# A change to a kernel

A Trainium2 kernel in raw Bass. Each change is traced through the code before it is run; then its result is given, and at the end why.

## The inputs

From the reference program:

~~~python
D_MODEL = 1024
BATCH = 1
SEQ = 256
DEPTH = 2
GRID_W = 64
EPS = 1e-6
Q_BLOCK = 128
ROPE_THETA = 10000.0
NEG_INF = -1e30
N_GROUPS = 4
GROUP_WIDTH = D_MODEL // N_GROUPS
MIX_WIDTH = N_GROUPS * GROUP_WIDTH
D_FF = 256 * ((8 * D_MODEL // 3 + 255) // 256)
NA_HEAD_DIM = 64
NA_HEADS = GROUP_WIDTH // NA_HEAD_DIM
NA_KH = 8
NA_KW = 16
MLA_HEADS = 4
MLA_V = GROUP_WIDTH // MLA_HEADS
MLA_NOPE = 64
MLA_ROPE = 32
MLA_Q_RANK = D_MODEL // 4
MLA_KV_RANK = D_MODEL // 8
DIFF_HEADS = 4
DIFF_V = GROUP_WIDTH // DIFF_HEADS
DIFF_QK = DIFF_V // 2
GQA_HEADS = 4
GQA_KV_HEADS = 2
GQA_DIM = GROUP_WIDTH // GQA_HEADS
T5_BUCKETS = 32
T5_MAX_DIST = 128
A_IN = 3 * NA_HEADS * NA_HEAD_DIM
B_IN = MLA_Q_RANK + MLA_KV_RANK + MLA_ROPE
C_IN = 3 * DIFF_HEADS * DIFF_V
D_IN = (GQA_HEADS + 2 * GQA_KV_HEADS) * GQA_DIM
IN_WIDTH = A_IN + B_IN + C_IN + D_IN
IN_SPLITS = [A_IN, A_IN + B_IN, A_IN + B_IN + C_IN]
DEPTH_2 = 1
HEAD_DIM = 64
RMS_EPS = 1e-6
NEG_INF_2 = -1e30
MOBA_TOPK = 3
def setup_inputs(seed=0):
    out = dict(first_inputs(seed))
    for name, value in second_inputs(seed + 1).items():
        if name != "x":
            out[name + "_2"] = value
    return out
def setup_inputs(seed=0):
    import zlib
    import numpy as np
    out = dict(_drawn_inputs(seed))
    spreads = {}
    factors = {'na_q_norm': 3.113,
     'na_k_norm': 3.04,
     'mla_q_lat_norm': 3.051,
     'mla_q_norm': 3.572,
     'mla_k_norm': 2.885,
     'diff_q_norm': 4.296,
     'diff_k_norm': 3.743,
     'gqa_q_norm': 3.563,
     'gqa_k_norm': 2.885,
     'ffn2_norm': 2.677,
     'pool_scale_2': 2.994,
     'sink_logits_2': 27.181}
    for name, (base, spread) in spreads.items():
        noise = np.random.default_rng([zlib.crc32(name.encode()), seed]).standard_normal(out[name].shape)
        drawn = base * np.exp(spread * noise) if base else spread * noise
        out[name] = __import__('jax').numpy.asarray(drawn.astype(out[name].dtype))
    for name, factor in factors.items():
        out[name] = (out[name] * factor).astype(out[name].dtype)
    return out
~~~

## The kernel

This version passes the check below. Parts that the changes do not touch are left out, as marked.

~~~python
from contextlib import ExitStack
import concourse.bass as bass
from concourse import mybir
F32 = mybir.dt.float32
F32R = mybir.dt.float32r
BF16 = mybir.dt.bfloat16
ALU = mybir.AluOpType
ACT = mybir.ActivationFunctionType
AX_X = mybir.AxisListType.X
P = 128
S = 256
T = S // P
D = 1024
DC = D // P
L = 2
F = 2816
FB = F // 256
GRID = 64
EPS = 1e-6
NEG = -1e30
A0, B0, C0, D0, W1 = 0, 768, 1184, 1952, 2464
IN_BLOCKS = [(0, 256), (256, 256), (512, 256), (768, 256), (1024, 160),
             (1184, 256), (1440, 256), (1696, 256), (1952, 256), (2208, 256)]
AX_, AZ, BQ, BK, BZ, CQ, CK, CV, CZ, GATE = 0, 512, 1024, 1536, 1792, 2304, 2816, 3328, 3840, 4352
PAX, PBQ, PBK, PBV, PCQ, PCK, PCV = 0, 512, 1024, 1152, 0, 1280, 1792
PW = W1
RING = 3
SLOT = 2048
# ... lines 29 to 35 stand in the diff
         ("proj", 6), ("norm", "C"), ("soft", 0), ("soft", 1), ("proj", 2), ("probs", 0), ("latent_up", 0),
         ("prep", "C"), ("probs", 1), ("pv", 0), ("norm", "B"), ("turn", "C"), ("pv", 1), ("score", 2),
# ... lines 38 to 41 left out
         ("probs", 6), ("prep", "yA"), ("norm", "yB"), ("probs", 7), ("pv", 6), ("pv", 7), ("norm", "yC"),
         ("yturn", "A"), ("score", 8), ("score", 9), ("soft", 8), ("prep", "yB"), ("prep", "yC"),
# ... lines 44 to 49 stand in the diff
MIX_SLOTS = [step for step in ORDER if step[0] in ("proj", "latent_up", "wout")]
SLOT_OF = {step: MIX_AT + n for n, step in enumerate(MIX_SLOTS)}
UP_AT = SLOT_OF[("latent_up", 0)]
ROOTS = [step[1] for step in ORDER if step[0] == "norm"]
STAT = {"A": (2, 16), "B": (18, 16), "C": (34, 32),
# ... lines 55 to 72 left out
HEAD = [0, 2, 1, 3]
TURN_FILLS = {"A": 2, "B": 4, "C": 2, "D": 2, "b": 3, "c": 4}
def number(order, pj0, tr0, fills_pj, fills_tr):
    pj, tr = {}, {}
    for step in order:
        pj[step], tr[step] = pj0, tr0
# ... lines 79 to 87 left out
        return 1 if step[1] in "ABCD" else 2
    return {"latent": 2, "probs": 2, "pool": 2, "mixpool": 2, "xturn": 1}.get(step[0], 0)
def build(nc, a):
    with ExitStack() as ctx:
        def sb(name, shape, dt=F32):
            return ctx.enter_context(nc.sbuf_tensor(name, shape, dt))
        def sem(name):
            return ctx.enter_context(nc.semaphore(name))
# ... lines 96 to 101 left out
        proj = sb("proj", [P, T, PW])
        up_buf = sb("up_buf", [P, 2048])
        qkT = [sb(f"qkT{i}", [P, 8, S]) for i in range(2)]
# ... lines 105 to 108 left out
        pooledT = sb("pooledT", [P, 4, S])
        row = sb("row", [P, NROW])
        cols_buf = sb("cols", [P, L + 1, NCOL])
        gain2 = sb("gain2", [P, L, DC])
        const = sb("const", [P, NCONST])
        stat = sb("stat", [P, 96])
        half = sb("half", [P, 32])
        ones = sb("ones", [P, P])
        smx = sb("smx", [P, 2, 4])
        ssum = sb("ssum", [P, 2, 4])
        sinkx = sb("sinkx", [P, 2, 4])
# ... lines 120 to 130 stand in the diff
        br_hi = act_hi[:].rearrange("p a b s -> p (a b) s")
        br_lo = act_lo[:].rearrange("p a b s -> p (a b) s")
        qk_b = up_buf[:, 0:1536].rearrange("p (t n) -> p t n", t=T)
# ... lines 134 to 138 left out
        na_bias = bias_buf[:, 1536:3072].rearrange("p (h j) -> p h j", h=4)
        zT = bias_buf[:].rearrange("p (b c s) -> p b c s", b=3, c=4)
# ... lines 141 to 147 stand in the diff
        squares = hn[:].rearrange("p t d -> p (t d)")
        squares2 = proj[:, 1, 0:DC * S]
        acc = ctx.enter_context(nc.psum_tensor("acc", [P, 4, 512], F32))
        pj_all = ctx.enter_context(nc.psum_tensor("pj", [P, 2, 2, 256], F32))
        pj = [pj_all[:, i] for i in range(2)]
        tr = [ctx.enter_context(nc.psum_tensor(f"tr{i}", [P, 4, P], F32)) for i in range(2)]
# ... lines 154 to 159 left out
        def score_ps(u):
            return acc[:, 2 * (u % 2):2 * (u % 2) + 2, :].rearrange("p b (h k) -> p (b h) k", h=2)
        def col(l, at, n=1):
            return cols_buf[:, l, at:at + n]
# ... lines 164 to 191 left out
        tables_in = sem("tables_in")
# ... lines 193 to 195 left out
        tr_full, tr_free = [[sem(f"tr_{w}{i}") for i in range(2)] for w in ("full", "free")]
# ... lines 197 to 199 left out
        vec = sem("vec")
# ... lines 201 to 207 left out
        prep_set = sem("prep_set")
        score_full = sem("score_full")
        max_set = sem("max_set")
# ... lines 211 to 213 left out
        y_set = sem("y_set")
# ... lines 215 to 220 left out
        pj_end, tr_end = 0, 0
        for l_ in range(L):
# ... lines 223 to 230 stand in the diff
            return l * len(PREP_SET) + PREP_SET.index(name) + 1
        def ynorm_no(l, name):
# ... lines 233 to 235 left out
        def wait_tr_full(eng, f):
            eng.wait_ge(tr_full[f % 2], f // 2 + 1)
        def wait_tr_done(eng, first, n):
            for f in range(max(first, first + n - 2), first + n):
                eng.wait_ge(tr_free[f % 2], f // 2 + 1)
# ... lines 241 to 254 left out
        for step in ORDER2:
# ... lines 256 to 259 left out
        def _(sp):
# ... lines 261 to 270 left out
            def load(slot_view, src, r, l, i=None):
                sp.wait_ge(lo_set, number_of(r, l, i))
                sp.dma_start(slot_view, src).then_inc(raw_in[r % RING], 16)
# ... lines 274 to 328 left out
        def _(pe):
# ... lines 330 to 422 left out
            def ffn(n, l, base, hv):
# ... lines 424 to 426 left out
                def blocks(pos, b, i, begun=lambda: None, first=False):
# ... lines 428 to 442 left out
            def token_proj(f, r, l, n, between=lambda: None):
                bank = begin_pj(f)
                wv = slot(r, l, None, DC, n)
                for t in range(T):
# ... lines 447 to 449 left out
                    if t == 0:
# ... lines 451 to 459 stand in the diff
                if u >= 2:
                    pe.wait_ge(y_set, u - 1)
                ps = score_ps(u)
# ... lines 463 to 467 left out
            def turn_probs(u, f0, nh, nk, ready=None):
                for m in range(2):
# ... lines 470 to 472 left out
                    heads = range(nh // 2 * m, nh // 2 * (m + 1))
                    for j, (h, kt) in enumerate((h, kt) for h in heads for kt in range(nk)):
                        ins = pe.transpose(bank[:, j, :], probs[u % 2][:, h, kt * P:(kt + 1) * P], ident)
                    ins.then_inc(tr_full[(f0 + m) % 2], 1)
            def weigh(u, f0, nh, nk, v):
                wait_tr_done(pe, f0, 2)
                ps = score_ps(u)
# ... lines 480 to 484 left out
            def pair_blocks(view, c0, n):
                return [[view[:, t, c0 + j * P:c0 + (j + 1) * P] for t in range(T)] for j in range(n)]
            def doubled():
                return [[k_twice[:, t, n * P:(n + 1) * P] for t in range(T)] for n in range(2)]
# ... lines 489 to 503 left out
            for l in range(L):
# ... lines 505 to 508 left out
                for step in ORDER:
# ... lines 510 to 516 left out
                    elif kind == "latent":
                        pe.wait_ge(prep_set, prep_no(l, "latent"))
                        f0 = tr_[step]
# ... lines 520 to 522 left out
                        ins.then_inc(tr_full[f0 % 2], 1)
# ... lines 524 to 526 left out
                        ins.then_inc(tr_full[(f0 + 1) % 2], 1)
                    elif kind == "latent_up":
                        wait_tr_done(pe, tr_[("latent", 0)], 2)
                        pe.wait_ge(lo_set, number_of(UP_AT, l) + RING)
# ... lines 531 to 539 left out
                    elif kind == "turn":
                        pe.wait_ge(prep_set, prep_no(l, k))
                        f0 = tr_[step]
                        if k == "A":
                            turn_blocks(f0, pair_blocks(proj, A0, 4), P)
                        elif k == "B":
                            turn_blocks(f0, [[qk_b[:, t, j * 96:(j + 1) * 96] for t in range(T)] for j in range(8)], 96)
# ... lines 547 to 553 stand in the diff
                            wait_tr_done(pe, tr_[("turn", m)], TURN_FILLS[m])
                        buf = qkT[QKT[m]]
                        tok = slice(t * P, (t + 1) * P)
                        def qk(h):
                            if m == "B":
                                return buf[0:96, h, tok], buf[0:96, 4 + h, :]
# ... lines 560 to 565 stand in the diff
                        scores(u0 + k, T, qk, (1, 3))
                    elif kind == "probs":
                        m, t, hf = UNITS[k]
                        if m == "C":
                            pe.wait_ge(prob_set, 4 * l + sum(u[0] == "C" for u in UNITS[:k + 1]))
# ... lines 571 to 573 left out
                    elif kind == "pv":
                        m, t, hf = UNITS[k]
                        f0 = tr_[("probs", k)]
                        if m != "B" and UNITS[k - 1][0] != m:
                            f = pj_[("proj", {"A": 2, "C": 7, "D": 9}[m])]
                            pe.wait_ge(pj_free[f % 2], f // 2 + 1)
                        def v(h, kt):
                            if m == "B":
                                return v_b[:, kt, h * 64:(h + 1) * 64]
                            c0 = {"A": A0 + 512 + HEAD[h] * 64, "C": C0 + 512 + (hf + 2 * h) * 64,
                                  "D": D0 + 384 + HEAD[h] // 2 * 64}[m]
                            return proj[:, kt, c0:c0 + 64]
                        weigh(u0 + k, f0, 2 if m == "C" else 4, T, v)
                    elif kind == "yturn":
                        pe.wait_ge(ynorm_set, ynorm_no(l, k))
                        c0 = 256 * "ABCD".index(k)
                        turn_blocks(tr_[step], pair_blocks(hn, c0, 2), P)
                    elif kind == "wout":
# ... lines 592 to 596 left out
                        pe.wait_ge(tr_free[f % 2], f // 2 + 1)
# ... lines 598 to 708 left out
        def _(act):
            def look_ahead(r, l, i=None):
                round_slot(r + 2, l, i)
            def round_slot(r, l, i=None, width=None):
# ... lines 713 to 715 left out
                act.activation(w_hi[r % RING][:, 0:w], raw[r % RING][:, 0:w], ACT.Copy).then_inc(hi_set, 1)
            def high_half(hv, k):
                act.activation(hT_hi[:, k, :], xT[:, k, :], ACT.Copy, scale=handover_gain(hv, k)).then_inc(hx_set, 1)
            def square_x(hv):
                if is_final(hv):
                    l = hv // 3 - 1
                    for k in range(DC):
                        act.activation(squares2[:, k * S:(k + 1) * S], xT[:, k, :], ACT.Square,
                                       scale=col(l, K_FINAL + k)).then_inc(sqx_set, 1)
# ... lines 725 to 732 left out
            def copy_rows(hv):
# ... lines 734 to 736 left out
                act.activation(r_row[:, 0:w, :], acc[:, 1, 0:w * S].rearrange("p (w s) -> p w s", w=w),
                               ACT.Copy).then_inc(r_set, 1)
# ... lines 739 to 757 left out
            def gain_out_y(l, f0, gain, pieces):
                for m in pieces:
                    wait_tr_full(act, f0 + m)
                    for c in range(2):
                        ins = act.activation(hT_hi[:, 2 * m + c, :],
# ... lines 763 to 774 stand in the diff
                def wait_evac(fills):
                    for f in fills[-2:]:
                        act.wait_ge(pj_free[f % 2], f // 2 + 1)
                last = root_no(l, name) - 1
                if name in ("latent", "yA", "yB", "yD"):
                    at = STAT[name][0]
                    if name == "latent":
                        wait_evac([pj_[("proj", 3)], pj_[("proj", 4)]])
                        parts = [(proj[:, t, B0 + c0:B0 + c0 + n], 2 * j + t)
                                 for j, (c0, n) in enumerate(((0, 256), (256, 128))) for t in range(T)]
                    else:
                        act.wait_ge(y_set, y0 + max(u for u, m in enumerate(UNITS) if m[0] == name[1]) + 1)
                        c0 = 256 * "ABCD".index(name[1])
# ... lines 788 to 793 left out
                else:
                    if name == "B":
                        wait_evac([pj_[("latent_up", 0)] + j for j in range(4)])
                        act.wait_ge(krope_set, l + 1)
                        src = qk_b
                    elif name == "yC":
                        act.wait_ge(y_set, y0 + max(u for u, m in enumerate(UNITS) if m[0] == "C") + 1)
                        src = hn[:, :, 512:768]
                    else:
                        blocks, c0, n = {"A": ((0, 1), A0, 512), "C": ((5, 6), C0, 512), "D": ((8, 9), D0, 384)}[name]
                        fills = sorted(pj_[("proj", b)] for b in blocks)
                        wait_evac(fills)
                        src = proj[:, :, c0:c0 + n]
# ... lines 807 to 811 left out
            def exps(u, nk, src, scale, before, parts=1):
                for h in range(4):
                    if h % (4 // parts) == 0:
                        act.wait_ge(max_set, before + h * parts // 4 + 1)
                    ins = act.activation(probs[u % 2][:, h, 0:nk * P], src[:, h, 0:nk * P], ACT.Exp,
                                         bias=smx[:, u % 2, h:h + 1], scale=scale,
                                         accum_out=ssum[:, u % 2, h:h + 1])
                    if (h + 1) % (4 // parts) == 0:
                        ins.then_inc(exp_set, 1)
            def probs_out(u, f0, nh, nk):
                for m in range(2):
                    wait_tr_full(act, f0 + m)
                    act.activation(probsT[u % 2][:, nh // 2 * m:nh // 2 * (m + 1), 0:nk, :],
                                   tr[(f0 + m) % 2][:, 0:nh // 2 * nk, :].rearrange("p (h k) q -> p h k q", k=nk),
                                   ACT.Copy).then_inc(tr_free[(f0 + m) % 2], 1)
# ... lines 827 to 833 stand in the diff
            act.wait_ge(col_in, 16)
            for q in range(4):
# ... lines 836 to 839 left out
                act.activation(w_hi[1][:, piece(q)], raw[1][:, piece(q)], ACT.Copy).then_inc(
# ... lines 841 to 843 left out
            act.dma_start(const[:, P:NCONST], a["const"][:, P:NCONST]).then_inc(tables_in, 16)
            for l in range(L):
                u0, pj_, tr_ = l * U, pj1[l], tr1[l]
# ... lines 847 to 849 left out
                act.dma_start(row[:], a["rows"][l:l + 1, :].to_broadcast((P, NROW))).then_inc(row_in, 16)
                ffn(2 * l, l, FFN1_AT, 3 * l)
                act.wait_ge(lam_in, l + 1)
                act.activation(lam[:, 0:2], lam[:, 0:2], ACT.Exp).then_inc(lam_exp, 1)
                look_ahead(FFN1_AT + 32, l)
# ... lines 855 to 865 stand in the diff
                    elif kind == "latent":
                        f0 = tr_[step]
                        for m in range(2):
                            wait_tr_full(act, f0 + m)
                            for c in range(2 - m):
                                g = (K_QLAT + c) if m == 0 else K_KVLAT
                                ins = act.activation(br_hi[:, 2 * m + c, :],
                                                     tr[(f0 + m) % 2][:, 2 * c:2 * c + 2, :].rearrange("p a b -> p (a b)"),
# ... lines 874 to 880 stand in the diff
                            bank = pj[f % 2].rearrange("p a b -> p (a b)")
                            if j < 2:
                                act.activation(qk_b[:, t, 0:384], bank[:, 0:384], ACT.Copy).then_inc(pj_free[f % 2], 1)
                            else:
                                kv = bank.rearrange("p (h d) -> p h d", h=4)
                                act.activation(qk_b[:, t, 384:768].rearrange("p (h d) -> p h d", h=4)[:, :, 0:64],
                                               kv[:, :, 0:64], ACT.Copy)
# ... lines 888 to 911 stand in the diff
                take_over(3 * l + 2)
                ffn(2 * l + 1, l, FFN2_AT, 3 * l + 2)
            act.dma_start(row[:, 0:8], a["sink_logits_2"].to_broadcast((P, 8))).then_inc(row_in, 16)
# ... lines 915 to 924 left out
            for step in ORDER2:
# ... lines 926 to 938 left out
                elif kind == "xturn":
                    wait_tr_full(act, tr2[step])
                    act.activation(x_tok[:, k // 2, 512 * (k % 2):512 * (k % 2) + 512],
                                   tr[tr2[step] % 2][:].rearrange("p a b -> p (a b)"), ACT.Copy
                                   ).then_inc(tr_free[tr2[step] % 2], 1)
# ... lines 944 to 955 left out
                elif kind == "split":
# ... lines 957 to 959 left out
                    act.activation(br_hi, zT[:, k], ACT.Copy).then_inc(bh_set, 1)
# ... lines 961 to 963 left out
                elif kind == "mout":
                    act.wait_ge(merged, 9 + k)
                    act.activation(hT_hi[:, 2 * k:2 * k + 2, :], mT[:, 2 * k:2 * k + 2, :], ACT.Copy).then_inc(bh_set, 1)
# ... lines 967 to 974 left out
        def _(dve):
            count = {}
            bh = [0]
            def step_(ins, s=vec):
                count[s] = count.get(s, 0) + 1
                ins.then_inc(s, 1)
                dve.wait_ge(s, count[s])
# ... lines 982 to 984 left out
            def look_ahead(r, l, i=None):
                rest_of_slot(r + 2, l, i)
# ... lines 987 to 1025 left out
            def means(hv):
                dve.wait_ge(ss_full, hv + 1)
                if is_final(hv):
                    step_(dve.tensor_scalar(xr[:, 2:4], acc[:, 0, 2:4], 1.0 / D, EPS, ALU.mult, ALU.add))
                    step_(dve.tensor_scalar(xr[:, 0:2], acc[:, 0, 0:2], 1.0 / D, None, ALU.mult))
                    dve.scalar_tensor_tensor(xr[:, 0:2], xr[:, 2:4], EPS, xr[:, 0:2], ALU.mult, ALU.add).then_inc(mean_set, 1)
                else:
                    dve.tensor_scalar(xr[:, 0:2], acc[:, 0, 0:2], 1.0 / D, EPS, ALU.mult, ALU.add).then_inc(mean_set, 1)
# ... lines 1034 to 1093 left out
            def groups_of(name):
                src, groups = {"A": (proj[:, :, A0:A0 + 512], 8), "B": (qk_b, 8), "C": (proj[:, :, C0:C0 + 512], 16),
                               "D": (proj[:, :, D0:D0 + 384], 6), "yA": (hn[:, :, 0:256], 1), "yB": (hn[:, :, 256:512], 1),
                               "yC": (hn[:, :, 512:768], 4), "yD": (hn[:, :, 768:1024], 1)}[name]
                width = src.shape[-1] // groups
                at, n = STAT[name]
                st = stat[:, at:at + n].rearrange("p (t g) -> p t g", t=T)
                return src.rearrange("p t (g d) -> p t g d", g=groups), st, groups, width
            def mean_squares(l, name):
                dve.wait_ge(sq_set, root_no(l, name))
                at = STAT[name][0]
# ... lines 1105 to 1108 left out
                _, st, groups, width = groups_of(name)
# ... lines 1110 to 1113 left out
            def normalize(l, name, signal):
                dve.wait_ge(rstd_set, root_no(l, name))
                v, st, groups, width = groups_of(name)
                if name == "yC":
# ... lines 1118 to 1147 stand in the diff
                step_(dve.tensor_tensor(y.rearrange("p (i b d) -> p b i d", i=2, b=2),
                                        score_ps(u)[:, 0, :].rearrange("p (b i d) -> p b i d", b=2, i=2),
                                        ssum[:, u % 2, :].rearrange("p (b i) -> p b i", b=2).unsqueeze(3).to_broadcast((P, 2, 2, 64)),
                                        ALU.mult), y_set)
            def gain_out_y(l, f0, gain, pieces):
                for m in pieces:
# ... lines 1154 to 1160 left out
                    ins.then_inc(tr_free[(f0 + m) % 2], 1)
# ... lines 1162 to 1169 left out
                dve.tensor_tensor(w_lo[1][:, piece(q)], raw[1][:, piece(q)], w_hi[1][:, piece(q)].bitcast(F32),
                                  ALU.subtract).then_inc(first_lo[q] if q < 3 else lo_set, 1)
# ... lines 1172 to 1178 stand in the diff
            for l in range(L):
                u0, pj_, tr_ = l * U, pj1[l], tr1[l]
# ... lines 1181 to 1183 left out
                dve.wait_ge(row_in, l * 16 + 16)
                lp = row[:, R_LAM:R_LAM + 128].rearrange("p (a b d) -> p a b d", a=2, b=2)
# ... lines 1186 to 1201 stand in the diff
                        if k == "latent":
                            dve.wait_ge(rstd_set, root_no(l, k))
                            at = STAT[k][0]
                            for j, (c0, n) in enumerate(((B0, 256), (B0 + 256, 128))):
                                c = proj[:, :, c0:c0 + n]
                                r = stat[:, at + 2 * j:at + 2 * j + 2].unsqueeze(2).to_broadcast((P, T, n))
                                step_(dve.tensor_tensor(c, c, r, ALU.mult), prep_set if j else vec)
# ... lines 1209 to 1222 stand in the diff
                        for m in range(2):
                            f = tr_[step] + m
                            bh[0] += 1
                            dve.wait_ge(bh_set, bh[0])
                            for c in range(2 - m):
                                g = (K_QLAT + c) if m == 0 else K_KVLAT
                                ins = dve.scalar_tensor_tensor(
# ... lines 1230 to 1237 stand in the diff
                        if m == "A":
                            dve.wait_ge(nab_set, l + 1)
                        elif m == "C":
                            dve.wait_ge(t5_bias_in, 16)
                        for h in range(2):
                            dve.wait_ge(score_full, 2 * u + h + 1)
                            two = slice(2 * h, 2 * h + 2)
                            ps, sc, mx = score_ps(u)[:, two, :], probs[u % 2][:, two, :], smx[:, u % 2, two]
                            if m in ("A", "C"):
                                if m == "A":
                                    b = na_bias[:, two, 128 * (1 - t):128 * (1 - t) + 256]
                                else:
                                    b = t5_bias.rearrange("p (i f) j -> p f i j", f=2)[:, hf, :, P * (1 - t):P * (1 - t) + 256]
                                for i in range(2):
# ... lines 1252 to 1265 stand in the diff
                        dve.wait_ge(exp_set, 2 * u + 2)
                        rs = ssum[:, u % 2, :]
# ... lines 1268 to 1277 left out
                    elif kind == "pv":
                        m, t, hf = UNITS[k]
# ... lines 1280 to 1284 left out
                        y = hn[:, t, 256 * g:256 * g + 256]
                        if m == "C":
                            step_(dve.tensor_tensor(y.rearrange("p (i f d) -> p f i d", i=2, f=2)[:, hf],
                                                    o.rearrange("p (i d) -> p i d", i=2),
                                                    ssum[:, u % 2, 0:2].unsqueeze(2).to_broadcast((P, 2, 64)), ALU.mult), y_set)
                        elif m == "B":
                            step_(dve.tensor_tensor(y.rearrange("p (h d) -> p h d", h=4), o.rearrange("p (h d) -> p h d", h=4),
                                                    ssum[:, u % 2, :].unsqueeze(2).to_broadcast((P, 4, 64)), ALU.mult), y_set)
                        else:
                            heads_out(y, u)
                take_over(3 * l + 2, FFN2_AT + 1, l, 1.0)
# ... lines 1296 to 1303 left out
            for step in ORDER2:
# ... lines 1305 to 1324 left out
                elif kind == "gate":
                    f = pj2[step]
                    wait_pj_full(dve, f)
                    dve.tensor_tensor(gate_buf[k % 3], pj[f % 2], both(r_row[:, 0, :]), ALU.mult).then_inc(pj_free[f % 2], 1)
                    dve.wait_ge(pj_free[f % 2], f // 2 + 1)
                    dve.sem_inc(g_set, 1)
                elif kind == "mixpool":
                    for m in range(2):
# ... lines 1333 to 1340 left out
                        ins.then_inc(tr_free[f % 2], 1)
# ... lines 1342 to 1477 left out
    const = np.zeros((P, NCONST), f)
# ... lines 1479 to 1482 left out
    seq, row, col = angles(pos), angles(pos // GRID), angles(pos % GRID)
    def cosines(*angs):
        return np.concatenate([np.concatenate([np.cos(g), np.cos(g)], 1) for g in angs], 1)
    def sines(*angs):
        return np.concatenate([np.concatenate([-np.sin(g), np.sin(g)], 1) for g in angs], 1)
    for at, table in ((I_MC, cosines(seq)), (I_MS, sines(seq)), (I_GC, cosines(row, col)), (I_GS, sines(row, col))):
# ... lines 1489 to 1513 left out
def kernel(**inputs):
# ... lines 1515 to 1522 left out
    def rows(l):
        first = 0.8 - 0.6 * np.exp(-0.3 * l)
        fixed = np.array([first, 1.0 - first], np.float32)
        return np.concatenate([g["na_q_norm"][l], g["na_k_norm"][l], g["mla_q_norm"][l], g["mla_k_norm"][l],
                               g["diff_q_norm"][l], g["diff_k_norm"][l], g["gqa_q_norm"][l], g["gqa_k_norm"][l],
# ... lines 1528 to 1540 stand in the diff
    arrays = {n: np.ascontiguousarray(v) for n, v in arrays.items()}
    aps = {n: nc.dram_tensor("in_" + n, v.shape, mybir.dt.from_np(v.dtype), kind="ExternalInput").ap()
           for n, v in arrays.items()}
    aps["rpb_skewed"] = nc.dram_tensor("rpb_skewed", (L, P, 1536), F32, kind="Internal").ap()
# ... lines 1545 to 1550 left out
~~~

## The check

Each version is built for the chip and then run in the instruction-level simulator with its race detector on. The run must end, and the outputs must be finite and agree with the reference within bounds. A version can fail by a data race, a semaphore race, a deadlock, NaN or inf, wrong values, a read of memory that it has not written, or a refusal by the build. The simulator fills memory that was never written with NaN and refuses most reads of bytes that still belong to an earlier tile. The race detector takes semaphore waits and drains, with what follows from them, as order. Queue order serves between TensorE's matmuls and transposes, except in the row-tile case below; on another engine it does not order a compute instruction's write after an earlier compute instruction's read, whatever the distance. It also counts as data races, when nothing orders them, two engines on one PSUM bank and 32-partition quadrant, reads included; two matmuls from different row tiles of one tiling mode into one bank and quadrant; and two Pool instructions in which different Q7 cores both read or both write the same 16 partitions, the cores being counted from each operand's start partition. A wait on an engine's compute instruction covers its earlier compute instructions. Most reads of SBUF or PSUM bytes last written under another tensor's name are refused, padding included.

## Change 1, to the kernel above

~~~diff
--- before.py
+++ after.py
@@ -29,7 +29,7 @@
 SLOTS = 81
 FFN1_AT, MIX_AT, FFN2_AT = 1, 34, 49
 R_NA, R_MLA, R_DIFF, R_GQA, R_LAM, R_LI, R_1LI, NROW = 0, 128, 320, 384, 512, 640, 641, 642
-K_FFN1, K_MIX, K_FFN2, K_BETA, K_QLAT, K_KVLAT, K_A, K_C, K_FINAL, NCOL = 0, 8, 16, 24, 32, 34, 35, 37, 39, 47
+K_FFN1, K_MIX, K_FFN2, K_BETA, K_QLAT, K_KVLAT, K_A, K_C, K_FINAL, K_B, NCOL = 0, 8, 16, 24, 32, 34, 35, 37, 39, 47, 49
 I_ID, I_MC, I_MS, I_GC, I_GS, I_NA, I_MB, I_MM, NCONST = 0, 128, 192, 256, 384, 512, 576, 832, 1088
 ORDER = [("proj", 0), ("proj", 1), ("norm", "A"), ("proj", 4), ("prep", "A"), ("proj", 3), ("norm", "latent"),
          ("turn", "A"), ("prep", "latent"), ("proj", 5), ("score", 0), ("score", 1), ("latent", 0),
@@ -44,6 +44,9 @@
          ("soft", 9), ("probs", 8), ("probs", 9), ("pv", 8), ("pv", 9), ("yturn", "B"), ("norm", "yD"),
          ("prep", "yD"), ("yturn", "C"), ("wout", "A"), ("wout", "B"), ("yturn", "D"), ("wout", "C"),
          ("wout", "D")]
+ORDER_ACT = [s for step in ORDER for s in ([("ahead", step), step] if step[0] in ("proj", "latent_up", "wout") else [step])]
+ORDER_DVE = [s for step in ORDER for s in ([("ahead", step)] + [step] * (step[0] == "wout") + [("means", 0)] * (step == ORDER[0])
+                                           if step[0] in ("proj", "latent_up", "wout") else [step])]
 UNITS = [("A", 0, 0), ("A", 1, 0), ("C", 0, 0), ("C", 0, 1), ("B", 0, 0), ("B", 1, 0), ("C", 1, 0), ("C", 1, 1),
          ("D", 0, 0), ("D", 1, 0)]
 QKT = {"B": 1, "C": 0, "A": 0, "D": 1}
@@ -120,11 +123,13 @@
         lam = sb("lam", [P, 4])
         xr = sb("xr", [P, 4])
         diag = sb("diag", [P, 4, P])
+        mla_rope = sb("mla_rope", [P, 2, T * 2 * 32])
         r_row = sb("r_row", [P, 2, S])
         raw = [sb(f"raw{i}", [P, SLOT]) for i in range(RING)]
         w_hi = [sb(f"w_hi{i}", [P, SLOT], F32R) for i in range(RING)]
         w_lo = [sb(f"w_lo{i}", [P, SLOT], F32R) for i in range(RING)]
         t5 = qkT[0][0:32, 0:3, :].rearrange("p c s -> p (c s)")
+        gqa_rope = diag[:].rearrange("p a b -> p (a b)").rearrange("p (i n) -> p i n", i=2)
         ident = const[:, I_ID:I_ID + P]
         silu_buf = proj[:, 0, 0:512].rearrange("p (c s) -> p c s", c=2)
         mT = qkT[0]
@@ -141,7 +146,7 @@
         pool_w = probs[0][:].rearrange("p a b -> p (a b)")[:, 0:512].rearrange("p (g d) -> p g d", g=4)
         final_row = hn[:, 0, :]
         square_out = probsT
-        turned = pooledT[:, 2:4, :].rearrange("p a b -> p (a b)")
+        turned = pooledT[:].rearrange("p a b -> p (a b)")
         squares_void = scratch[:, 0:1024].rearrange("p (n d) -> p n d", n=4)
         gate_buf = [scratch[:, i * 512:(i + 1) * 512].rearrange("p (c s) -> p c s", c=2) for i in range(3)]
         x_flat = xT[:].rearrange("p c s -> p (c s)")
@@ -223,8 +228,8 @@
             pj1[l_], tr1[l_], pj_end, tr_end = number(ORDER, pj_end, tr_end, pj_fills, tr_fills)
         pj_stop, tr_stop = [pj_end // L, pj_end], [tr_end // L, tr_end]
         pj2, tr2, _, _ = number(ORDER2, pj_end, tr_end, pj_fills, tr_fills)
-        PREP_SET = [s[1] for s in ORDER if s[0] == "prep" and s[1][0] != "y"]
-        YNORM_SET = [s[1][1] for s in ORDER if s[0] == "prep" and s[1][0] == "y"]
+        PREP_SET = [s[1] for s in ORDER_DVE if s[0] == "prep" and s[1][0] != "y"]
+        YNORM_SET = [s[1][1] for s in ORDER_DVE if s[0] == "prep" and s[1][0] == "y"]
         U = len(UNITS)
         BH = 6
         def prep_no(l, name):
@@ -451,9 +456,9 @@
                         between()
                 ins.then_inc(pj_full[f % 2], 1)
             def turn_blocks(f0, blocks, width):
-                for m in range(len(blocks) // 2):
+                for m in range((len(blocks) + 1) // 2):
                     bank = begin_tr(f0 + m)
-                    for j in range(4):
+                    for j in range(2 * min(2, len(blocks) - 2 * m)):
                         ins = pe.transpose(bank[0:width, j, :], blocks[2 * m + j // 2][j % 2], ident)
                     ins.then_inc(tr_full[(f0 + m) % 2], 1)
             def scores(u, nk, qk, signals):
@@ -547,7 +552,7 @@
                         elif k == "C":
                             turn_blocks(f0, pair_blocks(proj, C0, 4), P)
                         else:
-                            turn_blocks(f0, pair_blocks(proj, D0, 2) + doubled(), P)
+                            turn_blocks(f0, pair_blocks(proj, D0, 3), P)
                     elif kind == "score":
                         m, t, hf = UNITS[k]
                         if k == 0 or UNITS[k - 1][0] != m:
@@ -560,6 +565,9 @@
                             if m == "C":
                                 part = slice(64 * hf + 32 * (h // 2), 64 * hf + 32 * (h // 2) + 32)
                                 return buf[part, h % 2, tok], buf[part, 2 + h % 2, :]
+                            if m == "D":
+                                part = slice(64 * (h % 2), 64 * (h % 2) + 64)
+                                return buf[part, h // 2, tok], buf[part, 2, :]
                             h = HEAD[h]
                             part = slice(64 * (h % 2), 64 * (h % 2) + 64)
                             return buf[part, h // 2, tok], buf[part, 2 + h // 2, :]
@@ -763,12 +771,19 @@
                                              tr[(f0 + m) % 2][:, 2 * c:2 * c + 2, :].rearrange("p a b -> p (a b)"),
                                              ACT.Copy, scale=col(l, gain + 2 * m + c))
                     ins.then_inc(bh_set, 1)
-            def copy_fills(f0, n, dst, rows=P, gain=None, l=0):
+            def copy_fills(f0, n, dst, rows=P, gain=None, l=0, per=1):
                 for m in range(n):
                     wait_tr_full(act, f0 + m)
-                    by = {} if gain is None else {"scale": col(l, gain + m)}
+                    by = {} if gain is None else {"scale": col(l, gain + m // per)[0:rows]}
                     act.activation(dst[0:rows, 2 * m:2 * m + 2, :].rearrange("p a b -> p (a b)"),
                                    tr[(f0 + m) % 2][0:rows].rearrange("p a b -> p (a b)"),
+                                   ACT.Copy, **by).then_inc(tr_free[(f0 + m) % 2], 1)
+            def copy_gqa(f0):
+                for m in range(2):
+                    wait_tr_full(act, f0 + m)
+                    by = {} if m else {"scale": 0.125}
+                    act.activation(qkT[QKT["D"]][:, 2 * m:2 + m, :].rearrange("p a b -> p (a b)"),
+                                   tr[(f0 + m) % 2][:, 0:4 - 2 * m, :].rearrange("p a b -> p (a b)"),
                                    ACT.Copy, **by).then_inc(tr_free[(f0 + m) % 2], 1)
             def squares_of(l, name):
                 pj_, y0 = pj1[l], l * U
@@ -827,7 +842,11 @@
             def evacuate(f, c0, w):
                 wait_pj_full(act, f)
                 for t in range(T):
-                    ins = act.activation(proj[:, t, c0:c0 + w], pj[f % 2][:, t, 0:w], ACT.Copy, scale=xr[:, t:t + 1])
+                    dst, src = proj[:, t, c0:c0 + w], pj[f % 2][:, t, 0:w]
+                    if c0 == D0:
+                        dst = dst.rearrange("p (j k d) -> p k j d", j=2, k=2)
+                        src = src.rearrange("p (k j d) -> p k j d", k=2, j=2)
+                    ins = act.activation(dst, src, ACT.Copy, scale=xr[:, t:t + 1])
                 ins.then_inc(pj_free[f % 2], 1)
             act.dma_start(cols_buf[:], a["cols"]).then_inc(col_in, 16)
             act.dma_start(ident, a["const"][:, I_ID:I_ID + P]).then_inc(const_in, 16)
@@ -855,11 +874,12 @@
                 take_over(3 * l + 1)
                 if l == 0:
                     act.wait_ge(t5_out, 16)
-                for step in ORDER:
+                for step in ORDER_ACT:
                     kind, k = step
+                    if kind == "ahead" and k != MIX_SLOTS[-1]:
+                        look_ahead(SLOT_OF[k], l)
                     if kind == "proj":
                         c0, w = IN_BLOCKS[k]
-                        look_ahead(SLOT_OF[step], l)
                         if step == ORDER[0]:
                             act.wait_ge(xr_set, 3 * l + 2)
                         evacuate(pj_[step], c0, w)
@@ -874,7 +894,6 @@
                                                      ACT.Copy, scale=col(l, g))
                             ins.then_inc(bh_set, 1)
                     elif kind == "latent_up":
-                        look_ahead(UP_AT, l)
                         for j in range(4):
                             f, t = pj_[step] + j, j % 2
                             wait_pj_full(act, f)
@@ -888,24 +907,24 @@
                                 act.activation(v_b[:, t, :].rearrange("p (h d) -> p h d", h=4), kv[:, :, 64:128],
                                                ACT.Copy).then_inc(pj_free[f % 2], 1)
                     elif kind == "turn":
-                        copy_fills(tr_[step], TURN_FILLS[k], qkT[QKT[k]], 96 if k == "B" else P,
-                                   {"A": K_A, "C": K_C}.get(k), l)
+                        if k == "D":
+                            copy_gqa(tr_[step])
+                        elif k == "B":
+                            copy_fills(tr_[step], TURN_FILLS[k], qkT[QKT[k]], 96, K_B, l, 2)
+                        else:
+                            copy_fills(tr_[step], TURN_FILLS[k], qkT[QKT[k]], P, K_A if k == "A" else K_C, l)
                     elif kind == "norm":
                         squares_of(l, k)
                     elif kind == "yturn":
                         g = "ABCD".index(k)
                         gain_out_y(l, tr_[step] - g, K_BETA, [g])
-                    elif kind == "wout":
-                        if step != ORDER[-1]:
-                            look_ahead(SLOT_OF[step], l)
                     elif kind == "score":
                         m = UNITS[k][0]
                         u = u0 + k
-                        scale = {"A": None, "B": 96 ** -0.5, "C": None, "D": 0.125}[m]
-                        if scale is None:
+                        if m in ("A", "C"):
                             exps(u, T, probs[u % 2], -1.0, 2 * u, 2)
                         else:
-                            exps(u, T, score_ps(u), scale, 2 * u, 2)
+                            exps(u, T, score_ps(u), 1.0, 2 * u, 2)
                     elif kind == "probs":
                         probs_out(u0 + k, tr_[step], 2 if UNITS[k][0] == "C" else 4, T)
                 look_ahead(FFN2_AT - 1, l)
@@ -1118,30 +1137,45 @@
                     step_(dve.tensor_scalar(st, st, row[:, R_1LI:R_1LI + 1], None, ALU.mult))
                 step_(dve.tensor_tensor(v, v, st.unsqueeze(3).to_broadcast((P, T, groups, width)), ALU.mult), signal)
                 return v
-            def rotate(v, heads, base, width, axes, ctab, stab, signal):
-                for t in range(T):
-                    part = v[:, t, :, base:base + width]
-                    b = turned[:, 0:heads * width].rearrange("p (h d) -> p h d", h=heads)
+            def halves(ap, axes, o):
+                return ap.rearrange("p n h (a i d) -> p n h a i d", a=axes, i=2)[:, :, :, :, o, :]
+            def rotate(v, tables, axes, signal):
+                _, n, heads, width = v.shape
+                b = turned[:, 0:n * heads * width].rearrange("p (n h d) -> p n h d", n=n, h=heads)
+                cv, sv = [x.unsqueeze(2).to_broadcast((P, n, heads, width)) for x in tables]
+                if axes == 1:
                     for hf in range(2):
-                        def pick(ap, o):
-                            return ap.rearrange("p h (a i d) -> p h a i d", a=axes, i=2)[:, :, :, o, :]
-                        sv = const[:, stab + t * width:stab + (t + 1) * width].unsqueeze(1).to_broadcast((P, heads, width))
-                        step_(dve.tensor_tensor(pick(b, hf), pick(part, 1 - hf), pick(sv, hf), ALU.mult))
-                    cv = const[:, ctab + t * width:ctab + (t + 1) * width].unsqueeze(1).to_broadcast((P, heads, width))
-                    step_(dve.tensor_tensor(part, part, cv, ALU.mult))
-                    step_(dve.tensor_tensor(part, part, b, ALU.add), signal if t == T - 1 else vec)
+                        d = slice(16 * hf, 16 * hf + 16)
+                        e = slice(16 * (1 - hf), 16 * (1 - hf) + 16)
+                        step_(dve.tensor_tensor(b[:, :, :, d], v[:, :, :, e], sv[:, :, :, d], ALU.mult))
+                else:
+                    for hf in range(2):
+                        for t in range(n):
+                            ins = dve.tensor_tensor(halves(b, axes, hf)[:, t], halves(v, axes, 1 - hf)[:, t],
+                                                    halves(sv, axes, hf)[:, t], ALU.mult)
+                        step_(ins)
+                step_(dve.tensor_tensor(v, v, cv, ALU.mult))
+                step_(dve.tensor_tensor(v, v, b, ALU.add), signal)
+            def rope_tables(l):
+                dve.wait_ge(tables_in, 16)
+                for dst, at, n, w, axes, ctab, stab in ((mla_rope, R_MLA, 96, 32, 1, I_MC, I_MS),
+                                                        (gqa_rope, R_GQA, 64, 64, 2, I_GC, I_GS)):
+                    gain = row[:, at:at + 2 * n].rearrange("p (q n) -> p q n", q=2)[:, :, n - w:n]
+                    for t in range(T):
+                        cd, sd = [dst[:, i, 2 * w * t:2 * w * (t + 1)].rearrange("p (q d) -> p q d", q=2) for i in range(2)]
+                        cos, sin = [const[:, tab + t * w:tab + (t + 1) * w].unsqueeze(1).to_broadcast((P, 2, w))
+                                    for tab in (ctab, stab)]
+                        dve.tensor_tensor(cd, cos, gain, ALU.mult)
+                        for hf in range(2):
+                            def pick(ap, o):
+                                return ap.rearrange("p q (a i d) -> p q a i d", a=axes, i=2)[:, :, :, o, :]
+                            ins = dve.tensor_tensor(pick(sd, hf), pick(sin, hf), pick(gain, 1 - hf), ALU.mult)
+                step_(ins)
             def copy_twice(c0, signal):
                 for t in range(T):
                     kv = proj[:, t, c0:c0 + 128].rearrange("p (n d) -> p n d", n=2)
                     step_(dve.tensor_copy(k_twice[:, t, :].rearrange("p (n c d) -> p n c d", n=2, c=2),
                                           kv.unsqueeze(2).to_broadcast((P, 2, 2, 64))), signal if t == T - 1 else vec)
-            def gains(v, c0, heads, width, signal):
-                h0 = 0
-                for j, n in enumerate(heads):
-                    g = row[:, c0 + j * width:c0 + (j + 1) * width].unsqueeze(1).unsqueeze(1).to_broadcast((P, T, n, width))
-                    part = v[:, :, h0:h0 + n, :]
-                    step_(dve.tensor_tensor(part, part, g, ALU.mult), signal if j == 1 else vec)
-                    h0 += n
             def negated(out, scores_, bias, scale, low):
                 return dve.tensor_tensor_reduce(out, scores_, bias, scale, 3.0e38, ALU.add, ALU.min, low)
             def heads_out(y, u):
@@ -1172,7 +1206,7 @@
             rest_of_slot(2, 0)
             sum_chunks(0)
             for l in range(L):
-                for at, scale in ((K_A, 0.125), (K_C, 32 ** -0.5)):
+                for at, scale in ((K_A, 0.125), (K_C, 32 ** -0.5), (K_B, 96 ** -0.5)):
                     step_(dve.tensor_scalar(col(l, at), col(l, at), scale, None, ALU.mult))
             dve.tensor_tensor(gain2[:], cols_buf[:, 0:L, K_FINAL:K_FINAL + DC], cols_buf[:, 1:L + 1, 0:DC], ALU.mult
                               ).then_inc(gain2_set, 1)
@@ -1186,16 +1220,17 @@
                 sl = turned[:, 0:64].rearrange("p (a d) -> p a d", a=2)
                 step_(dve.tensor_tensor(sl, lp[:, :, 0, :], lp[:, :, 1, :], ALU.mult))
                 step_(dve.tensor_reduce(lam[:, 0:2], sl, AX_X, ALU.add), lam_in)
+                rope_tables(l)
                 dve.wait_ge(lam_exp, l + 1)
                 step_(dve.tensor_tensor(lam[:, 2:3], lam[:, 1:2], lam[:, 0:1], ALU.subtract))
                 step_(dve.tensor_tensor(lam[:, 2:3], lam[:, 2:3], row[:, R_LI:R_LI + 1], ALU.subtract))
                 take_over(3 * l + 1, FFN1_AT + 34, l, 0.5)
-                for step in ORDER:
+                for step in ORDER_DVE:
                     kind, k = step
-                    if kind == "proj":
-                        look_ahead(SLOT_OF[step], l)
-                        if step == ORDER[0]:
-                            means(3 * l + 1)
+                    if kind == "ahead" and k != MIX_SLOTS[-1]:
+                        look_ahead(SLOT_OF[k], l)
+                    elif kind == "means":
+                        means(3 * l + 1)
                     elif kind == "norm":
                         mean_squares(l, k)
                     elif kind == "prep":
@@ -1209,14 +1244,14 @@
                         elif k in ("A", "C"):
                             normalize(l, k, prep_set)
                         elif k == "B":
-                            v = normalize(l, k, vec)
-                            gains(v, R_MLA, (4, 4), 96, vec)
-                            rotate(v, 8, 64, 32, 1, I_MC, I_MS, prep_set)
+                            normalize(l, k, vec)
+                            rotate(qk_b.rearrange("p t (n h d) -> p (t n) h d", n=2, h=4)[:, :, :, 64:96],
+                                   [mla_rope[:, i, :].rearrange("p (n d) -> p n d", n=2 * T) for i in range(2)], 1, prep_set)
                         elif k == "D":
                             v = normalize(l, k, vec)
-                            gains(v, R_GQA, (4, 2), 64, vec)
-                            rotate(v, 6, 0, 64, 2, I_GC, I_GS, vec)
-                            copy_twice(D0 + 256, prep_set)
+                            ropes = [gqa_rope[:, i, :].rearrange("p (t q d) -> p t q d", t=T, q=2) for i in range(2)]
+                            rotate(v[:, :, 0:4, :], [x[:, :, 0, :] for x in ropes], 2, vec)
+                            rotate(v[:, :, 4:6, :], [x[:, :, 1, :] for x in ropes], 2, prep_set)
                         else:
                             normalize(l, k, ynorm_set)
                     elif kind == "latent":
@@ -1230,8 +1265,6 @@
                                     br_lo[:, 2 * m + c, :], tr[f % 2][:, 2 * c:2 * c + 2, :].rearrange("p a b -> p (a b)"),
                                     col(l, g), br_hi[:, 2 * m + c, :].bitcast(F32), ALU.mult, ALU.subtract)
                             ins.then_inc(tr_free[f % 2], 1)
-                    elif kind == "latent_up":
-                        look_ahead(UP_AT, l)
                     elif kind == "score":
                         m, t, hf = UNITS[k]
                         u = u0 + k
@@ -1252,14 +1285,10 @@
                                     ins = negated(sc[:, i, :], ps[:, i, :], b[:, i, :], -1.0, mx[:, i:i + 1])
                                 step_(ins, max_set)
                             else:
-                                step_(dve.tensor_reduce(mx, ps, AX_X, ALU.max, negate=True))
-                                step_(dve.tensor_scalar(mx, mx, 96 ** -0.5 if m == "B" else 0.125, None, ALU.mult), max_set)
+                                step_(dve.tensor_reduce(mx, ps, AX_X, ALU.max, negate=True), max_set)
                     elif kind == "yturn":
                         g = "ABCD".index(k)
                         gain_out_y(l, tr_[step] - g, K_BETA, [g])
-                    elif kind == "wout":
-                        if step != ORDER[-1]:
-                            look_ahead(SLOT_OF[step], l)
                     elif kind == "soft":
                         m, t, hf = UNITS[k]
                         u = u0 + k
@@ -1528,13 +1557,16 @@
                                g["diff_lambda"][l].reshape(-1), fixed])
     def columns(*vectors):
         return np.concatenate([v.reshape(-1, P).T for v in vectors], 1)
+    def mla_nope(v):
+        return np.concatenate([v[:64], np.ones(P - 64, np.float32)])
     arrays["rows"] = np.stack([rows(l) for l in range(L)])
     cols = [columns(g["ffn1_norm"][l], g["mix_norm"][l], g["ffn2_norm"][l], g["na_beta"][l],
                                        g["mla_beta"][l], np.tile(g["diff_subln"][l], 4), g["gqa_beta"][l],
                                        g["mla_q_lat_norm"][l], g["mla_kv_lat_norm"][l],
                                        np.tile(g["na_q_norm"][l], 2), np.tile(g["na_k_norm"][l], 2),
                                        np.tile(g["diff_q_norm"][l], 4), np.tile(g["diff_k_norm"][l], 4),
-                                       g["final_norm"][l]) for l in range(L)]
+                                       g["final_norm"][l], mla_nope(g["mla_q_norm"][l]), mla_nope(g["mla_k_norm"][l]))
+            for l in range(L)]
     arrays["xT"] = g["x"][0].T.reshape(DC, P, S).transpose(1, 0, 2)
     arrays["cols"] = np.stack(cols + [np.pad(columns(g["norm_g_2"][0], g["pool_scale_2"][0]), ((0, 0), (0, NCOL - 12)))]).transpose(1, 0, 2)
     arrays["mla_up"] = np.concatenate([g["mla_w_uq"][:, 0:P], g["mla_w_uq"][:, P:2 * P], g["mla_w_ukv"]], 2)
~~~

### Trace

1. The hunks in order:
- Constants: `K_B` at columns 47 and 48, `NCOL` 49.
- `ORDER_ACT` and `ORDER_DVE` move the look-aheads into `("ahead", step)` entries.
- New SBUF tensor `mla_rope`; new view `gqa_rope` over `diag`; `turned` now starts at `pooledT` column 0.
- `PREP_SET` and `YNORM_SET` are built from `ORDER_DVE`.
- `turn_blocks` takes an odd block count; turn D sends three blocks.
- `qk` gains a D branch (banks of `acc`).
- `copy_fills` gains `per`; new `copy_gqa`.
- `evacuate` permutes heads when `c0 == D0`.
- ACT loop: ahead, turn copies, exp scale 1.0.
- `rotate` rewritten, `rope_tables` added, `gains` removed.
- K_B scaled by 96^-0.5; DVE loop, prep B and D; one reduce on `max_set`.
- Host columns gain two `mla_nope` vectors.

2. Does a look-ahead get lost or doubled? `MIX_SLOTS[-1]` is ("wout","D"), which is also `ORDER[-1]`. On ACT each proj, latent_up and wout step is preceded by an ahead entry, and `k != MIX_SLOTS[-1]` skips the last, as `step != ORDER[-1]` did. On DVE the first entry yields ahead, then ("means", 0), so `means(3 * l + 1)` still follows the first look-ahead. Prep entries keep their sequence, so prep numbers are unchanged.

3. Columns: the old list filled 47 columns; `mla_nope` returns 64 + 64 = 128 values, one column each, so 49 = `NCOL`. The third slab still pads by `NCOL - 12`. K_B scales the whole q column, rope rows (ones) included. In turn B, fills 0 and 1 use `m // 2 = 0` (blocks 0 to 3, q) and fills 2 and 3 use column 48 (blocks 4 to 7, k). The scale slice is `[0:rows]`, 96 rows, like the source. DVE scales K_B before prep B; PE waits on `prep_set` and ACT on `tr_full`, so ACT's read follows.

4. Softmax: `smx` for B and D is now the negated maximum of scores already scaled, and Exp uses scale 1.0. For D the 0.125 sits on `copy_gqa` fill 0 only, the q blocks. `step_(..., max_set)` still fires once per half, so the counts `2 * u + 1` and `2 * u + 2` hold.

5. Rope tables: per t, `cd` is cos times gain, and `sd` half hf is sin half hf times gain half 1-hf. The old result was x[1-hf]·g[1-hf]·sin[hf], so the algebra agrees. `dst[:, i, 2*w*t : 2*w*(t+1)]` for w = 64, t = 1 covers 128 to 256, the end of `gqa_rope`'s 256; for w = 32, t = 1 it covers 64 to 128 of `mla_rope`'s 128. The writes are disjoint, and the final `step_(ins)` covers the earlier ones. Reads of `const` follow `tables_in`, and reads of `row` follow `row_in`.

6. Could `diag` be rewritten between the tables and prep D? Its other writers are in omitted lines. The mixer handover scales by `xr[:, t:t + 1]` in `evacuate`, a token-major scale, so the printed lines show no need for the row form there. The release of `diag` by an earlier reader is likewise not printed; no fault can be rested on it.

7. `rotate` for B: `(t n)` merges because t steps 768 and n steps 384, giving four rows, [P,4,4,32]. It uses 512 floats of `turned`; the limit is 1024. For D q it is 2·4·64 = 512, for k 256. Each operand has three free dims after `[:, t]` or the 16-wide slice. In the axes 2 path the two t multiplies write disjoint halves of b and one `step_` covers both; the in-place multiply of v comes after both halves are waited for. The k call reuses `turned` after the q call's last wait.

8. Head permutation: `evacuate` sends source head 2k + j to position 2j + k, so positions hold heads 0, 2, 1, 3. Transposed block 0 carries heads 0 (partitions 0-63) and 2 (64-127); block 1 carries heads 1 and 3; block 2 carries key heads 0 and 1. In `qk`, h = 0: part 0-63, block 0, key 0. h = 1: part 64-127, head 2, key head 1. h = 2: head 1, key 0. h = 3: head 3, key 1. The `v` choice `HEAD[h] // 2` and `heads_out` follow the same order, so the values are right.

9. Turn D: `range((3 + 1) // 2)` gives two fills; m = 1 runs j in 0, 1. `copy_gqa` m = 1 writes `[:, 2:3]` from `tr[..., 0:2]`. Both fills match `TURN_FILLS["D"] = 2`.

10. Which row tile writes which bank in score D? `score_ps(u)` returns `acc[:, 2*(u%2) : 2*(u%2)+2, :]` split as `(b h)` with h = 2, so entries 0 and 1 share one 2 KiB bank, and entries 2 and 3 the next. Before, D went through `h = HEAD[h]`, with `part = slice(64 * (h % 2), ...)`: entries 0 and 1 were heads 0 and 2, both at partitions 0-63; entries 2 and 3 were heads 1 and 3, both at 64-127. One row tile per bank. C does the same: `32 * (h // 2)` gives entries 0 and 1 one part.

11. Now unit 8 (m = D, t = 0, u = 8 in layer 0, banks 0 and 1): entry 0 has operands at partitions 0-63, entry 1 at 64-127, and both write bank 0. Entries 2 and 3 repeat this in bank 1. The output covers 128 token partitions, so all four quadrants are shared. The Trainium skill's TensorE page says a matmul's row tile comes from where its operands start in SBUF and that such tiles run concurrently; its PSUM page says different row tiles may not access one bank at once and that software must order them.

12. Does anything order entry 0 before entry 1? The signals are `(1, 3)`, so `score_full` counts after entries 1 and 3; no printed line makes PE wait between entries 0 and 1. The body of `scores` is partly left out, but the diff does not change it, and the one-tile-per-bank arrangement it served needed no such wait. Queue order does not serve across row tiles of one tiling mode in one bank and quadrant under the check.

13. Forecast: values, counts and shapes agree by hand. The weak place is the D branch of `qk`, which puts row tiles 0 and 64 into each score bank with no printed order between them. That happens at every D unit, starting with unit 8 of layer 0, and should be reported as a PSUM data race. The `diag` reuse is only a lesser uncertainty.

Verdict before the run: it fails with a data race (chance of passing: 7 in 100).

### Result

The version failed with a data race.

~~~text
PsumBankConflict: PSUM bank conflict (core 0): PE WRITE(acc) and the earlier PE WRITE(acc) both use PSUM bank 0, partitions 0-31, and nothing orders them: the earlier instruction is PE instruction #2265 and engine PE is only synchronized with PE instructions through #2256. PSUM collision: two Tensor Engine matmuls from different row tiles (stationary operands at SBUF partitions 0 and 64, tiling mode 64x128) write the same PSUM bank quadrant (partitions 0-127 and 0-127) without ordering. The PE array runs different row tiles of one tiling mode concurrently; on trn2 this is NRT error 1004 (PSUM_COLLISION) at 4 or more fp32 columns per matmul and silently wrong sums at 1-2 columns.
Prior Instruction I-2059 :  PE Matmult wait:S[y_set]>=7 out=[dt.float32@acc_set:[[2048, 128], [1, 256]]] in=[dt.float32@qkT1_set+512:[[2048, 64], [1, 256]], dt.float32@qkT1_set:[[2048, 64], [1, 128]]] start_tensor_calc=True stop_tensor_calc=True tile_size=(64, 128) tile_position=(0, 0) 
Current Instruction I-2060 :  PE Matmult out=[dt.float32@acc_set+256:[[2048, 128], [1, 256]]] in=[dt.float32@qkT1_set+131584:[[2048, 64], [1, 256]], dt.float32@qkT1_set+131072:[[2048, 64], [1, 128]]] start_tensor_calc=True stop_tensor_calc=True tile_size=(64, 128) tile_position=(64, 0)  update:S[score_full]++1
~~~

## Trying a fix

Steps 10 to 12 hold: I-2059 is unit 8's entry 0, tile (0, 0), and I-2060 entry 1, tile (64, 0), at acc+256, both in bank 0. The D branch's `h % 2` partitions set it off; pairs need `h // 2`, with values and outputs in that order.

~~~diff
--- before.py
+++ after.py
@@ -567,6 +567,6 @@
                                 return buf[part, h % 2, tok], buf[part, 2 + h % 2, :]
                             if m == "D":
-                                part = slice(64 * (h % 2), 64 * (h % 2) + 64)
-                                return buf[part, h // 2, tok], buf[part, 2, :]
+                                part = slice(64 * (h // 2), 64 * (h // 2) + 64)
+                                return buf[part, h % 2, tok], buf[part, 2, :]
                             h = HEAD[h]
                             part = slice(64 * (h % 2), 64 * (h % 2) + 64)
@@ -590,5 +590,5 @@
                                 return v_b[:, kt, h * 64:(h + 1) * 64]
                             c0 = {"A": A0 + 512 + HEAD[h] * 64, "C": C0 + 512 + (hf + 2 * h) * 64,
-                                  "D": D0 + 384 + HEAD[h] // 2 * 64}[m]
+                                  "D": D0 + 384 + h // 2 * 64}[m]
                             return proj[:, kt, c0:c0 + 64]
                         weigh(u0 + k, f0, 2 if m == "C" else 4, T, v)
@@ -1317,6 +1317,7 @@
                                                     o.rearrange("p (i d) -> p i d", i=2),
                                                     ssum[:, u % 2, 0:2].unsqueeze(2).to_broadcast((P, 2, 64)), ALU.mult), y_set)
-                        elif m == "B":
-                            step_(dve.tensor_tensor(y.rearrange("p (h d) -> p h d", h=4), o.rearrange("p (h d) -> p h d", h=4),
+                        elif m in ("B", "D"):
+                            step_(dve.tensor_tensor(y.rearrange("p (h d) -> p h d", h=4),
+                                                    score_ps(u)[:, 0, :].rearrange("p (h d) -> p h d", h=4),
                                                     ssum[:, u % 2, :].unsqueeze(2).to_broadcast((P, 4, 64)), ALU.mult), y_set)
                         else:
~~~

Entries 0 and 1 now take heads 0 and 1 from partitions 0-63 in one bank, entries 2 and 3 heads 2 and 3 from 64-127 in the next. Values use `h // 2` and outputs leave in natural order, so all three places agree. Signals and `y_set` counts are unchanged. The risk is a hidden later fault, chiefly the reuse of `diag` in layer 1 or of `pooledT`; the first run had already got past layer 0's tables. Chance of passing: 84 in 100.

The patched version passed the check.

The pass confirms that one row tile per score bank removes the reported conflict and that the outputs stay within bounds; the patched version was not run on a chip. The patch cures the fault by placement and adds no wait. It keeps the three-block turn and the unduplicated keys, and gives up only the 0, 2, 1, 3 entry order for D. Its three hunks were not tested apart. No other printed place needs the mend.

## Why change 1 failed

Matmuls from different row tiles of one tiling mode may not write one PSUM bank and quadrant at once. The Trainium skill's PSUM page leaves that order to software, and the check counts a missing order as a race. Before the change, D's keys were laid out twice by `copy_twice`, so both entries of a bank could read the same partitions, and placement alone protected the bank.

A chip would be harmed: the message names error 1004 at 4 or more columns, and these matmuls have 256.

The trace in hindsight. The forecast was right, and steps 10 to 12 decided it. Step 12 rested partly on the left-out body of `scores`; the message settles that nothing there orders the pair.

Step 8 is right that the heads come out as 0, 2, 1, 3. The new `qk` branch takes the entries in that placed order, which sets neighbouring entries on different halves; before, the same head order with the old placement did not. Right values say nothing of which row tile writes a bank. Step 6 leaned on left-out lines for `diag`; the patched version leaves `gqa_rope` alone and passes, so the check finds no fault there.

To carry over. When a change alters which SBUF partitions a matmul's operands start at, or which bank it writes, list for each PSUM bank the row tiles that write it; two row tiles of one tiling mode in one bank and quadrant need an order other than the TensorE queue.
